# A change to a kernel

A Trainium2 kernel in raw Bass for eight cores. Each change is traced through the code before it is run; then its result is given, and at the end why.

## The inputs

From the reference program:

~~~python
D_MODEL = 2048
BATCH = 4
SEQ = 4096
DEPTH = 1
CONV_WIDTH = D_MODEL // 2
CONV_KERNEL = 31
ATTN_WIDTH = D_MODEL - CONV_WIDTH
N_HEADS = 16
HEAD_DIM = ATTN_WIDTH // N_HEADS
MIX_WIDTH = CONV_WIDTH + ATTN_WIDTH
DILATED_PATTERNS = ((128, 1), (512, 4), (2048, 16))
SPLITS = (CONV_WIDTH, CONV_WIDTH, CONV_WIDTH, ATTN_WIDTH, ATTN_WIDTH, ATTN_WIDTH, ATTN_WIDTH)
IN_WIDTH = sum(SPLITS)
SPLIT_POINTS = tuple(int(i) for i in np.cumsum(SPLITS)[:-1])
RMS_EPS = 1e-6
LN_EPS = 1e-5
MASK_VALUE = -1e30
def setup_inputs(seed: int = 0) -> dict:
    key = jax.random.key(seed)
    ks = jax.random.split(key, 13)
    f32 = jnp.float32
    nrm = lambda k, shape, scale: jax.random.normal(k, shape, f32) * scale
    return {
        "x": nrm(ks[0], (BATCH, SEQ, D_MODEL), 1.0),
        "norm_g": 1.0 + nrm(ks[1], (DEPTH, D_MODEL), 0.02),
        "w_in": nrm(ks[2], (DEPTH, D_MODEL, IN_WIDTH), D_MODEL ** -0.5),
        "conv_w": nrm(ks[3], (DEPTH, CONV_KERNEL, CONV_WIDTH), CONV_KERNEL ** -0.5),
        "conv_b": nrm(ks[4], (DEPTH, CONV_WIDTH), 0.01),
        "conv_norm_g": 1.0 + nrm(ks[5], (DEPTH, CONV_WIDTH), 0.02),
        "conv_norm_b": nrm(ks[6], (DEPTH, CONV_WIDTH), 0.01),
        "conv_pw_w": nrm(ks[7], (DEPTH, CONV_WIDTH, CONV_WIDTH), CONV_WIDTH ** -0.5),
        "conv_pw_b": nrm(ks[8], (DEPTH, CONV_WIDTH), 0.01),
        "q_norm_g": 1.0 + nrm(ks[9], (DEPTH, HEAD_DIM), 0.02),
        "k_norm_g": 1.0 + nrm(ks[10], (DEPTH, HEAD_DIM), 0.02),
        "w_out": nrm(ks[11], (DEPTH, MIX_WIDTH, D_MODEL), MIX_WIDTH ** -0.5),
    }
~~~

## The kernel

This version passes the check below. Parts that the changes do not touch are left out, as marked.

~~~python
import numpy as np
import ml_dtypes
from contextlib import ExitStack
import concourse.bass as bass
import concourse.mybir as mybir
from concourse.bass_utils import run_bass_kernel_spmd
F32 = mybir.dt.float32
BF16 = mybir.dt.bfloat16
ALU = mybir.AluOpType
AF = mybir.ActivationFunctionType
D = 2048
S = 4096
NB = 4
TPC = 2048
TB = 1024
IN_W = 7168
COL = dict(val=0, glu=1024, gate=2048, q=3072, k=4096, v=5120, bg=6144)
RMS_EPS = 1e-6
LN_EPS = 1e-5
SB_BASE = 16512
SB_END = 229344
NVT = 45
def by_place(ap):
    return ap.rearrange("p (r j) -> p r j", r=16)
def in_time(ap):
    return ap.rearrange("p (r j) -> p j r", r=16)
def by_time(ap):
    return ap.rearrange("p (j r) -> p r j", r=16)
def sl(start, count, step=1):
    return slice(start, start + (count - 1) * step + 1, step)
class Signal:
    def __init__(self, sem, step, known):
        self.sem, self.step, self.known = sem, step, known
        self.n, self.values = 0, {}
    def tick(self, *key):
        self.n += self.step
        self.values[key] = self.n
        return self.sem, self.step
    def at(self, *key):
        return self.sem, self.known.get(key, 1)
    def now(self):
        return self.sem, self.n
class Signals:
    def __init__(self, nc, es, known):
        self.nc, self.es, self.known, self.all = nc, es, known, {}
    def make(self, name, step=1):
        s = Signal(self.es.enter_context(self.nc.semaphore(name)), step, self.known.get(name, {}))
        self.all[name] = s
        return s
    def table(self):
        return {n: s.values for n, s in self.all.items()}
class Psum:
    def __init__(self, sg, known):
        self.full_sem = [sg.make(f"psum_full{u}").sem for u in range(12)]
        self.free_sem = [sg.make(f"psum_free{u}").sem for u in range(12)]
        self.before, self.place, self.known = [None] * 8, {}, known
        self.uses = [0] * 12
    def take(self, key, unit):
        banks = (unit,) if unit < 8 else (2 * unit - 16, 2 * unit - 15)
        held = {self.before[b] for b in banks if self.before[b]}
        self.uses[unit] += 1
        self.place[key] = (unit, self.uses[unit])
        for b in banks:
            self.before[b] = self.place[key]
        return [(self.free_sem[u], n) for u, n in sorted(held)]
    def unit(self, key):
        return (self.place.get(key) or self.known[key])[0]
    def filled(self, key):
        return self.full_sem[self.unit(key)], 1
    def freed(self, key):
        return self.free_sem[self.unit(key)], 1
    def full(self, key):
        unit, n = self.known.get(key, (8, 1))
        return self.full_sem[unit], n
    def done(self, key):
        unit, n = self.known.get(key, (8, 1))
        return self.free_sem[unit], n
class Mem:
    def __init__(self, nc):
        self.nc, self.n = nc, 0
    def at(self, name, shape, dt, off):
        self.n += 1
        size = int(np.prod(shape[1:])) * (2 if dt == BF16 else 4)
        end = off + (size + 31) // 32 * 32
        assert end <= SB_END, (name, end)
        return self.nc.alloc_sbuf_tensor_at(f"{name}_{self.n}", list(shape), dt, offset=off), end
def build_once(known, known_units):
    nc = bass.Bass("TRN2", target_bir_lowering=False)
    dt_in = lambda name, shape, dt=F32: nc.dram_tensor(name, list(shape), dt, kind="ExternalInput").ap()
# ... lines 90 to 93 left out
    vecq_d = dt_in("vecq", [128, 3, 32])
    pwb_d = dt_in("pwb", [128, 8])
    qkg_d = dt_in("qkg", [128, 2])
    pw_d = dt_in("pw", [1024, 1024])
    w_out = dt_in("w_out", [D, D])
    flag_d = dt_in("flag", [128, 1])
# ... lines 100 to 104 left out
    out_d = nc.dram_tensor("out", [TPC, D], F32, kind="ExternalOutput").ap()
    kT_s = nc.dram_tensor("kT_s", [8, 128, 2 * TPC], BF16, kind="Internal").ap()
    v_s = nc.dram_tensor("v_s", [8, 2, 256, 8, 132], BF16, kind="Internal").ap()
    h_s = nc.dram_tensor("h_s", [128, 16, TB], BF16, kind="Internal").ap()
    u_s = nc.dram_tensor("u_s", [2, 4, 32, 4, 264], BF16, kind="Internal").ap()
    sw_s = nc.dram_tensor("sw_s", [2, 4, 32, 4, 256], BF16, kind="Internal").ap()
    d_s = nc.dram_tensor("d_s", [4, 1, TB], F32, kind="Internal").ap()
    es = ExitStack()
    sg = Signals(nc, es, known)
    P = Psum(sg, known_units)
    mem = Mem(nc)
    pos = SB_BASE
    def keep(name, shape, dt):
        nonlocal pos
        t, pos = mem.at(name, shape, dt, pos)
        return t
# ... lines 121 to 126 left out
    mixT = keep("mixT", [128, 16, TB], BF16)
    ident = keep("ident", [128, 128], BF16)
    onesbd = keep("onesbd", [128, 128], BF16)
    onesq = keep("onesq", [128, 128], BF16)
    identq = keep("identq", [128, 32], BF16)
    taps = keep("taps", [128, 8, 144], BF16)
    vecq = keep("vecq", [128, 3, 32], F32)
    vec05 = keep("vec05", [128, 2, 32], F32)
    vec025 = keep("vec025", [128, 2, 32], F32)
    pwb05 = keep("pwb05", [128, 8], F32)
    qkg = keep("qkg", [128, 2], F32)
    flag = keep("flag", [128, 1], F32)
    u_tail = keep("u_tail", [128, 8, 4, 8], BF16)
    arena = pos
    wkv3 = mem.at("wkv3", [128, 16, 512], BF16, SB_END - 16384)[0]
    htail = mem.at("htail", [128, 16, 32], BF16, SB_END - 16384 - 1024)[0]
    wkv = wbuf + [wkv3]
    masks = mem.at("masks", [128, 4, 1024], BF16, SB_END - 8192)[0]
    def region(specs, start):
        out, p = {}, start
        for name, count, shape, dt in specs:
            ts = []
            for i in range(count):
                t, p = mem.at(name + (str(i) if count > 1 else ""), shape, dt, p)
                ts.append(t)
            out[name] = ts if count > 1 else ts[0]
        return out, p
    NORM_SPEC = [("xt", 3, [128, D], F32), ("xn", 2, [128, D], BF16), ("gbt", 1, [128, D], F32), ("ss", 2, [128, 1], F32),
                 ("rs", 2, [128, 1], F32)]
    KV_SPEC = [("vnat", 1, [128, 8, 8, 2, 66], BF16), ("ksq", 2, [128, TB], BF16), ("kln", 2, [128, TB], F32),
               ("kTo", 2, [128, TB], BF16)]
    kvb, p0 = region(KV_SPEC, arena)
    nb, p1 = region(NORM_SPEC, p0)
    assert p1 <= SB_END - 16384 - 1024
    cvy, py = region([("y", 1, [128, 32, 256], F32)], arena)
    y = cvy["y"]
    gth, pe_ = mem.at("gth", [128, TB], F32, py)
    cvb, pc = region([("ybf", 2, [128, 4, 256], BF16), ("ysq", 2, [128, 4, 256], BF16), ("th", 1, [128, TB], F32),
                      ("ubf", 2, [128, 4, 264], BF16), ("us", 2, [128, 4, 264], BF16), ("wt", 2, [128, 144, 32], BF16)], pe_)
    lnb, pl = region([("th2", 2, [128, 4, 256], F32), ("vp", 2, [128, 4, 256], F32), ("mean", 1, [128, 256], F32),
                      ("tmp", 1, [128, 256], F32), ("rstd", 1, [128, 256], F32), ("swb", 2, [128, 4, 256], BF16),
                      ("swT", 1, [128, 8, TB], BF16)], pe_)
    qb, pq = region([("qsq", 2, [128, TB], BF16), ("qln", 1, [128, TB], F32)], pl)
    assert max(pc, pq) <= SB_END - 8192
    atb, pa = region([("bth", 1, [128, TB], F32), ("inv", 1, [128, TB], F32), ("den", 2, [128, 2, 8], F32),
                      ("rden", 2, [128, 2, 8], F32)], arena)
    otb, _ = region([("xr", 6, [128, 512], F32), ("ot", 4, [128, 512], F32)], pa)
    atb2, pa = region([("kTw", 2, [128, 3 * TB], BF16), ("vt", 2, [128, NVT, 132], BF16), ("pt", 6, [128, 1024], BF16),
# ... lines 175 to 177 left out
    PP = [nc.alloc_psum_tensor(f"PP{i}", [128, 1024], F32) for i in range(4)]
    PPb = [t.bitcast(BF16) for t in PP]
    def bank(b):
        return PP[b // 2][:, (b % 2) * 512:(b % 2) * 512 + 512]
    def bank_bf(b):
        return PPb[b // 2][:, (b % 2) * 1024:(b % 2) * 1024 + 1024].rearrange("p (c t) -> p c t", c=8)
    def pair(key):
        return PP[P.unit(key) - 8]
    ident_in = sg.make("ident_in", 16)
    consts_in = sg.make("consts_in", 16)
    vec05_made = sg.make("vec05_made")
    masks_in = sg.make("masks_in", 16)
    kv_w_in = [sg.make(f"kv_w_in{i}", 16) for i in range(4)]
    w_in_slot = [sg.make(f"w_in{i}", 16) for i in range(3)]
    x_in = [sg.make(f"x_in{i}", 16) for i in range(3)]
    gb_in = sg.make("gb_in", 16)
    s0_ss = sg.make("s0_ss")
# ... lines 195 to 202 left out
    h_stored = sg.make("h_stored", 16)
# ... lines 204 to 213 left out
    stat_added = sg.make("stat_added")
    var_made = sg.make("var_made")
    rstd_ln = sg.make("rstd_ln")
    rstd_made = sg.make("rstd_made")
    y_centred = sg.make("y_centred")
    y_scaled = sg.make("y_scaled")
    th2_made = sg.make("th2_made")
    vp_made = sg.make("vp_made")
    sw_stored = sg.make("sw_stored", 16)
    sw_in = sg.make("sw_in", 16)
    swish_made = sg.make("swish_made")
    gth_made = sg.make("gth_made")
    k_in = [sg.make(f"k_in{i}", 16) for i in range(2)]
    vt_in = [sg.make(f"vt_in{i}", 16) for i in range(2)]
    qsq_made = sg.make("qsq_made")
    qexp_made = sg.make("qexp_made")
    gate_tanh = sg.make("gate_tanh")
    mask_made = sg.make("mask_made")
# ... lines 232 to 248 left out
    def weight(stage, blk, kind, i=0):
        n = order[stage, blk, kind, i]
        return (wpw if kind == "pw" else wbuf)[n % 3], w_in_slot[n % 3].at(n), n
    ORDER = (0, 1, 3, 2)
    HOF = {0: hTB, 1: hTA, 3: hTB, 2: hTA}
# ... lines 254 to 266 left out
    def norm_act(e):
        for it in range(34):
            if it >= 2:
                n = it - 2
                blk, tt = ORDER[n // 8], n % 8
                if n in (16, 24):
                    e.wait_ge(*P.full(("k", ORDER[n // 8 - 2], 7)))
                if n == 24:
                    e.wait_ge(*htail_made.at())
                key = ("tr", n, 0)
                e.wait_ge(*P.full(key))
                e.copy(out=HOF[blk][:, 0:8, tt * 128:tt * 128 + 128], in_=bank_bf(P.unit(key))).then_inc(*P.freed(key))
            if it < 32:
                i = it % 2
                e.wait_ge(*x_in[it % 3].at(it))
                if it >= 2:
                    e.wait_ge(*P.full(("tr", it - 2, 1)))
                e.activation(out=nb["xn"][i][:], in_=nb["xt"][it % 3][:], func=AF.Square,
                             accum_out=nb["ss"][i][:]).then_inc(*s0_ss.tick(it))
                e.wait_ge(*s0_ss.now())
                e.activation(out=nb["rs"][i][:], in_=nb["ss"][i][:], func=AF.Ln, bias=RMS_EPS,
                             scale=1.0 / D).then_inc(*s0_ln.tick(it))
                e.wait_ge(*s0_ln.now())
                e.activation(out=nb["rs"][i][:], in_=nb["rs"][i][:], func=AF.Exp, scale=-0.5).then_inc(*s0_rs.tick(it))
            yield
    def norm_dve(e):
        e.wait_ge(*gb_in.at())
        for it in range(34):
            if it >= 2:
# ... lines 296 to 302 left out
                e.wait_ge(*P.full(key))
                e.tensor_copy(out=HOF[blk][:, 8:16, tt * 128:tt * 128 + 128], in_=bank_bf(P.unit(key))).then_inc(*P.freed(key))
            if 1 <= it <= 32:
                n = it - 1
                e.wait_ge(*s0_rs.at(n))
                e.scalar_tensor_tensor(out=nb["xn"][n % 2][:], in0=nb["xt"][n % 3][:], scalar=nb["rs"][n % 2][:],
                                       in1=nb["gbt"][:], op0=ALU.mult, op1=ALU.mult).then_inc(*s0_xn.tick(n))
            yield
    def norm_pe(e):
# ... lines 312 to 325 left out
    def norm_steps(bg, i, slot):
        if slot % 2 if 0 < i < 3 else i == 0 and slot % 2 == 0:
            next(bg, None)
    def first_steps(bg, cb, tt):
        if tt < 7 if cb == 0 else tt % 2:
            next(bg, None)
    def v_order(i):
        return [(cb, tt) for cb in range(2) for tt in range(8)] if i == 0 else [(cb, tt) for tt in range(8) for cb in range(2)]
    def kv_pe(e, i, bg):
        blk = ORDER[i]
        H = HOF[blk]
# ... lines 337 to 339 left out
        for n, (cb, tt) in enumerate(v_order(i)):
            e.wait_ge(*P.done(("tr", 8 * i + tt, 0)))
            e.wait_ge(*P.done(("tr", 8 * i + tt, 1)))
            if i == 0 and tt == 0:
                e.wait_ge(*kv_w_in[cb].at())
# ... lines 345 to 355 left out
        def proj(hp, half):
            key = ("k", blk, hp)
            if half == 0:
                if i == 0 and hp % 4 == 0:
                    e.wait_ge(*kv_w_in[2 + hp // 4].at())
                for s in P.take(key, 8 + hp % 2):
                    e.wait_ge(*s)
            for c in range(16):
                m = e.matmul(pair(key)[:, half * 512:half * 512 + 512], lhsT=wkv[2 + hp // 4][:, c, (hp % 4) * 128:(hp % 4) * 128 + 128],
                             rhs=H[:, c, half * 512:half * 512 + 512], start=(c == 0), stop=(c == 15))
            if half == 1:
                m.then_inc(*P.filled(key))
# ... lines 368 to 385 left out
    def kv_act(e, i, bg):
        blk = ORDER[i]
        if i == 0:
            for _ in range(3):
                next(bg)
        for cb, tt in v_order(i):
            if i == 0:
                first_steps(bg, cb, tt)
            elif cb == 0:
                norm_steps(bg, i, tt)
            if cb == 0:
                if tt == 0 and i:
                    e.wait_ge(*v_stored.at(ORDER[i - 1]))
                key = ("v", blk, 0, tt)
                e.wait_ge(*P.full(key))
                e.copy(out=kvb["vnat"][:, 0:4, tt, :, 0:64],
                       in_=bank(P.unit(key)).rearrange("p (g h e) -> p g h e", h=2, e=64)).then_inc(*P.freed(key))
        for hp in range(8):
            key, kn, j = ("k", blk, hp), ("kn", blk, hp), hp % 2
            e.wait_ge(*P.full(key))
            if hp >= 2:
                e.wait_ge(*P.full(("kn", blk, hp - 2)))
            e.activation(out=kvb["ksq"][j][:], in_=pair(key)[:], func=AF.Square).then_inc(*ksq_made.tick(blk, hp))
            norm_steps(bg, i, 8 + hp)
            e.wait_ge(*P.full(kn))
            if hp >= 2:
                e.wait_ge(*P.done(("k", blk, hp - 2)))
            elif i:
                e.wait_ge(*P.done(("k", ORDER[i - 1], hp + 6)))
            e.activation(out=kvb["kln"][j][:].rearrange("p (j r) -> p j r", r=16), in_=in_time(pair(kn)[:]), func=AF.Ln,
                         bias=RMS_EPS, scale=1.0 / 64).then_inc(*P.freed(kn))
            e.wait_ge(*P.done(kn))
            e.activation(out=kvb["kln"][j][:], in_=kvb["kln"][j][:], func=AF.Exp, scale=-0.5).then_inc(*kexp_made.tick(blk, hp))
    def kv_dve(e, i, bg):
        blk = ORDER[i]
        vnat = kvb["vnat"]
        ones_v = vnat[:].rearrange("p g t h e -> p (g t h) e")[:, :, 64:66]
        if i == 0:
            for _ in range(3):
                next(bg)
        for cb, tt in v_order(i):
            if i == 0:
                first_steps(bg, cb, tt)
            elif cb == 0:
                norm_steps(bg, i, tt)
            if cb == 1:
                if tt == 0 and i:
                    e.wait_ge(*v_stored.at(ORDER[i - 1]))
                if tt == 0 and i in (0, 2):
                    e.memset(ones_v, 1.0).then_inc(*(ones_set.tick(2) if i else ones_set.tick(0, 0)))
                if tt == 0 and i == 0:
                    e.wait_ge(*consts_in.at())
                    e.wait_ge(*ones_set.now())
                    e.tensor_scalar(out=ones_v, in0=ones_v, scalar1=flag[:, 0:1], scalar2=None,
                                    op0=ALU.mult).then_inc(*ones_set.tick(0))
                key = ("v", blk, 1, tt)
                e.wait_ge(*P.full(key))
                e.tensor_copy(out=vnat[:, 4:8, tt, :, 0:64],
                              in_=bank(P.unit(key)).rearrange("p (g h e) -> p g h e", h=2, e=64)).then_inc(*P.freed(key))
        for hp in range(8):
            key, j = ("k", blk, hp), hp % 2
            norm_steps(bg, i, 8 + hp)
            e.wait_ge(*kexp_made.at(blk, hp))
            if hp >= 2:
                e.wait_ge(*k_stored[j].at(blk, hp - 2))
            elif i:
                e.wait_ge(*k_stored[j].at(ORDER[i - 1], hp + 6))
            e.scalar_tensor_tensor(out=kvb["kTo"][j][:].rearrange("p (j r) -> p j r", r=16), in0=in_time(pair(key)[:]),
                                   scalar=qkg[:, 1:2], in1=kvb["kln"][j][:].rearrange("p (j r) -> p j r", r=16),
                                   op0=ALU.mult, op1=ALU.mult).then_inc(*P.freed(key))
        if i == 1:
            for q in range(4):
                m = e.tensor_copy(out=htail[:, :, 8 * q:8 * q + 8].rearrange("p c (j s) -> p c j s", s=4),
                                  in_=hTA[:].rearrange("p c (s q j) -> p q c j s", q=4, j=64)[:, q, :, 62:64])
            m.then_inc(*htail_made.tick())
    def kv_sp(e, i, bg):
        blk = ORDER[i]
# ... lines 463 to 465 left out
        for cb, tt in v_order(i):
# ... lines 467 to 470 left out
            if i == 2 and cb == 0:
                for half in range(2):
                    e.wait_ge(*P.done(("tr", 23, half)))
                e.dma_start(out=h_s[:, 2 * tt:2 * tt + 2], in_=hTB[:, 2 * tt:2 * tt + 2]
                            ).then_inc(*(h_stored.tick() if tt == 7 else h_stored.tick(tt)))
        e.wait_ge(*ones_set.at(i // 2 * 2))
        for cb, tt in v_order(i):
            e.wait_ge(*P.done(("v", blk, cb, tt)))
        for h in range(2):
            e.dma_start(out=v_s[:, h, blk * 64:blk * 64 + 64].rearrange("g j t e -> j g (t e)"),
                        in_=kvb["vnat"][64 * h:64 * h + 64].rearrange("p g t h e -> p g (t h e)")
                        ).then_inc(*(v_stored.tick(blk) if h else v_stored.tick(blk, 0)))
        for hp in range(8):
            norm_steps(bg, i, 8 + hp)
            e.wait_ge(*P.done(("k", blk, hp)))
            e.dma_start(out=kT_s[hp, :, blk * TB:(blk + 1) * TB],
                        in_=kvb["kTo"][hp % 2][:]).then_inc(*k_stored[hp % 2].tick(blk, hp))
    def of_phase(ap, q):
        return ap.rearrange("p (s q j) -> p q j s", q=4, j=64)[:, q]
    def by_steps(ap):
        return ap.rearrange("p (j s) -> p s j", s=4)
    def conv_pe(e, blk):
        def proj(kind, c, u):
            wb, w_ok, n = weight("conv", blk, kind, c // 4)
            e.wait_ge(*w_ok)
            key = (kind, blk, c)
            for s in P.take(key, u):
                e.wait_ge(*s)
            for half in range(2):
                for ck in range(16):
                    m = e.matmul(pair(key)[:, half * 512:half * 512 + 512], lhsT=wb[:, ck, (c % 4) * 128:(c % 4) * 128 + 128],
                                 rhs=hTA[:, ck, half * 512:half * 512 + 512], start=(ck == 0), stop=(ck == 15))
            m.then_inc(*P.filled(key))
            w_last[n] = key
        def halo(wi):
            for kind, name, b in (("hv", "val", 4), ("hg", "glu", 5)):
                wb, w_ok, n = weight("conv", blk, name, wi)
                e.wait_ge(*w_ok)
                key = (kind, wi)
                for s in P.take(key, b):
                    e.wait_ge(*s)
                for j in range(4):
                    for ck in range(16):
                        m = e.matmul(bank(b)[:, 32 * j:32 * j + 32], lhsT=wb[:, ck, j * 128:(j + 1) * 128],
                                     rhs=htail[:, ck, :], start=(ck == 0), stop=(ck == 15))
                m.then_inc(*P.filled(key))
        def conv(c):
            key = ("cv", blk, c)
            for s in P.take(key, 10):
                e.wait_ge(*s)
            e.wait_ge(*u_in[c % 2].at(blk, c))
            e.wait_ge(*wt_made.at(blk, c))
            wt = cvb["wt"][c % 2][:].rearrange("k (x p) c -> k x (p c)", p=4)
            for g in range(4):
                for d in range(9):
                    m = e.matmul(pair(key)[:, 256 * g:256 * g + 256], lhsT=wt[:, 9 * g + d, :],
                                 rhs=cvb["us"][c % 2][:, g, 8 - d:264 - d], start=(d == 0), stop=(d == 8))
            m.then_inc(*P.filled(key))
        def stats(c):
            for kind, tile, ok, b in (("S", "ybf", ybf_made, 6), ("Q", "ysq", ysq_made, 7)):
# ... lines 531 to 567 left out
        for co in range(8):
# ... lines 569 to 577 left out
    def conv_act(e, blk):
        if blk == 2:
            e.wait_ge(*v_stored.at(2))
            e.wait_ge(*k_stored[0].at(2, 6))
            e.wait_ge(*k_stored[1].at(2, 7))
        else:
            e.wait_ge(*mixb_made.at(2, 7, 1))
        def squares(c):
            e.wait_ge(*P.done(("cv", blk, c)))
            if c >= 2:
                e.wait_ge(*stat_added.at(blk, c - 2))
            e.copy(out=cvb["ybf"][c % 2][:], in_=y[:, 4 * c:4 * c + 4, :]).then_inc(*ybf_made.tick(blk, c))
            e.activation(out=cvb["ysq"][c % 2][:], in_=y[:, 4 * c:4 * c + 4, :], func=AF.Square).then_inc(*ysq_made.tick(blk, c))
        def gate(c):
            e.wait_ge(*P.full(("gate", blk, c)))
            if c:
                e.wait_ge(*P.done(("gate", blk, c - 1)))
            e.activation(out=gth[:], in_=pair(("gate", blk, c))[:], func=AF.Tanh, scale=0.5).then_inc(*gth_made.tick(blk, c))
        for c in range(8):
            if c:
                e.wait_ge(*u_made.at(blk, c - 1))
            if blk == 2 and c % 4 == 0:
                wi = c // 4
                e.wait_ge(*P.full(("hg", wi)))
                e.activation(out=cvb["th"][:, 0:128], in_=bank(5)[:, 0:128], func=AF.Tanh, scale=0.5).then_inc(*P.freed(("hg", wi)))
                e.wait_ge(*P.done(("hv", wi)))
            e.wait_ge(*P.full(("glu", blk, c)))
            e.activation(out=cvb["th"][:], in_=pair(("glu", blk, c))[:], func=AF.Tanh,
                         scale=0.5).then_inc(*P.freed(("glu", blk, c)))
            if c:
                squares(c - 1)
        gate(0)
        gate(1)
        squares(7)
        gate(2)
        e.wait_ge(*P.done(("Q", blk)))
        e.activation(out=lnb["rstd"][:], in_=lnb["tmp"][:], func=AF.Ln, bias=LN_EPS).then_inc(*rstd_ln.tick(blk))
        e.wait_ge(*rstd_ln.now())
        e.activation(out=lnb["rstd"][:], in_=lnb["rstd"][:], func=AF.Exp, scale=-0.5).then_inc(*rstd_made.tick(blk))
        for c in range(8):
            i = c % 2
            if c >= 2:
                e.wait_ge(*swish_made.at(blk, c - 2))
            e.wait_ge(*y_scaled.at(blk, c))
            for g in range(4):
                n = 4 * c + g
                m = e.activation(out=lnb["th2"][i][:, g, :], in_=y[:, n, :], func=AF.Tanh, scale=vec05[:, 0, n:n + 1],
                                 bias=vec05[:, 1, n:n + 1])
            m.then_inc(*th2_made.tick(blk, c))
            for g in range(4):
                n = 4 * c + g
                m = e.activation(out=lnb["vp"][i][:, g, :], in_=y[:, n, :], func=AF.Identity, scale=vec025[:, 0, n:n + 1],
                                 bias=vec025[:, 1, n:n + 1])
            m.then_inc(*vp_made.tick(blk, c))
            if c < 5:
                gate(3 + c)
    def conv_dve(e, blk):
        if blk == 2:
            e.wait_ge(*v_stored.at(2))
            e.wait_ge(*k_stored[0].at(2, 6))
            e.wait_ge(*k_stored[1].at(2, 7))
        def tap_weights(c):
            if c >= 2:
                e.wait_ge(*P.full(("cv", blk, c - 2)))
            e.tensor_tensor(out=cvb["wt"][c % 2][:], in0=identq[:].unsqueeze(1).to_broadcast([128, 144, 32]),
                            in1=taps[:, c, :].unsqueeze(2).to_broadcast([128, 144, 32]), op=ALU.mult).then_inc(*wt_made.tick(blk, c))
        def taken(c):
            e.wait_ge(*P.full(("cv", blk, c)))
            e.tensor_tensor(out=y[:, 4 * c:4 * c + 4, :], in0=pair(("cv", blk, c))[:].rearrange("p (g j) -> p g j", g=4),
                            in1=vecq[:, 0, 4 * c:4 * c + 4].unsqueeze(2).to_broadcast([128, 4, 256]),
                            op=ALU.add).then_inc(*P.freed(("cv", blk, c)))
        if blk == 2:
            e.wait_ge(*taps_made.at())
        tap_weights(0)
        tap_weights(1)
        def gated(c):
            e.wait_ge(*gth_made.at(blk, c))
            e.scalar_tensor_tensor(out=mixT[:, c, :], in0=gth[:], scalar=1.0, in1=pair(("gate", blk, c))[:],
                                   op0=ALU.add, op1=ALU.mult).then_inc(*P.freed(("gate", blk, c)))
        for c in range(8):
            ub = cvb["ubf"][c % 2]
            if blk == 2 and c % 4 == 0:
                wi = c // 4
                e.wait_ge(*P.done(("hg", wi)))
                e.wait_ge(*P.full(("hv", wi)))
                e.scalar_tensor_tensor(out=u_tail[:, c:c + 4].rearrange("p c q i -> p (c q i)"), in0=cvb["th"][:, 0:128],
                                       scalar=1.0, in1=bank(4)[:, 0:128], op0=ALU.add, op1=ALU.mult).then_inc(*P.freed(("hv", wi)))
            if c >= 2:
                e.wait_ge(*u_stored.at(blk, c - 2))
            elif blk == 3:
                e.wait_ge(*u_stored.at(2, c + 6))
            if blk == 2:
                e.wait_ge(*P.done(("hv", c // 4)))
            else:
                e.wait_ge(*u_made.at(2, c))
            e.tensor_copy(out=ub[:, :, 0:8], in_=u_tail[:, c])
            e.wait_ge(*P.done(("glu", blk, c)))
            for q in range(4):
                m = e.scalar_tensor_tensor(out=ub[:, q, 8:264].rearrange("p (j s) -> p j s", s=4), in0=of_phase(cvb["th"][:], q),
                                           scalar=1.0, in1=of_phase(pair(("val", blk, c))[:], q), op0=ALU.add, op1=ALU.mult)
                if q == 2:
                    m.then_inc(*u_made.tick(blk, c, 0))
            m.then_inc(*P.freed(("val", blk, c)))
            e.wait_ge(*P.done(("val", blk, c)))
            e.tensor_copy(out=u_tail[:, c], in_=ub[:, :, 256:264]).then_inc(*u_made.tick(blk, c))
            if c == 1 and blk == 3:
                for n in range(4):
                    e.wait_ge(*ot_out[n].at(2, 28 + n))
            if c:
                taken(c - 1)
            if 1 <= c < 7:
                tap_weights(c + 1)
        if blk == 2:
            e.wait_ge(*h_stored.at())
        gated(0)
        gated(1)
        taken(7)
        gated(2)
        mean, rstd, tmp = lnb["mean"], lnb["rstd"], lnb["tmp"]
        e.wait_ge(*P.full(("S", blk)))
        e.wait_ge(*P.full(("Q", blk)))
        e.tensor_scalar(out=mean[:], in0=bank(6)[:, 0:256], scalar1=1.0 / 1024, scalar2=None,
                        op0=ALU.mult).then_inc(*P.freed(("S", blk)))
        e.wait_ge(*P.done(("S", blk)))
        e.tensor_tensor(out=tmp[:], in0=mean[:], in1=mean[:], op=ALU.mult).then_inc(*var_made.tick(blk))
        e.wait_ge(*var_made.now())
        e.scalar_tensor_tensor(out=tmp[:], in0=bank(7)[:, 0:256], scalar=1.0 / 1024, in1=tmp[:], op0=ALU.mult,
                               op1=ALU.subtract).then_inc(*P.freed(("Q", blk)))
        def each(ap):
            return ap[:].unsqueeze(1).to_broadcast([128, 4, 256])
        def scaled(c):
            yc = y[:, 4 * c:4 * c + 4, :]
            e.tensor_tensor(out=yc, in0=yc, in1=each(mean), op=ALU.subtract).then_inc(*y_centred.tick(blk, c))
            e.wait_ge(*y_centred.now())
            if c == 0:
                e.wait_ge(*rstd_made.at(blk))
            e.tensor_tensor(out=yc, in0=yc, in1=each(rstd), op=ALU.mult).then_inc(*y_scaled.tick(blk, c))
        scaled(0)
        for c in range(8):
            i = c % 2
            if c < 7:
                scaled(c + 1)
            e.wait_ge(*vp_made.at(blk, c))
            e.wait_ge(*th2_made.at(blk, c))
            if c >= 2:
                e.wait_ge(*sw_stored.at(blk, c - 2))
            e.scalar_tensor_tensor(out=lnb["swb"][i][:], in0=lnb["th2"][i][:], scalar=1.0, in1=lnb["vp"][i][:], op0=ALU.add,
                                   op1=ALU.mult).then_inc(*swish_made.tick(blk, c))
            if c < 5:
                gated(3 + c)
    def pw_dve(e, blk):
        for c in range(8):
            e.wait_ge(*P.done(("gate", blk, c)))
        for co in range(8):
            key = ("pw", blk, co)
            e.wait_ge(*P.full(key))
            for q in range(4):
                out = mixT[:, co, :].rearrange("p (s q j) -> p q s j", q=4, j=64)[:, q]
                m = e.scalar_tensor_tensor(out=out, in0=by_steps(pair(key)[:, 256 * q:256 * q + 256]), scalar=pwb05[:, co:co + 1],
                                           in1=out, op0=ALU.add, op1=ALU.mult)
            m.then_inc(*P.freed(key))
    def conv_sp(e, blk):
        for c in range(8):
            us = cvb["us"][c % 2]
            e.wait_ge(*u_made.at(blk, c))
            if c >= 2:
                e.wait_ge(*u_in[c % 2].at(blk, c - 2))
            elif blk == 3:
                e.wait_ge(*u_in[c % 2].at(2, c + 6))
            e.dma_start(out=u_s[c % 2].rearrange("g c q j -> (g c) q j"), in_=cvb["ubf"][c % 2][:]).then_inc(*u_stored.tick(blk, c))
            e.wait_ge(*u_stored.now())
            if c >= 2:
                e.wait_ge(*P.full(("cv", blk, c - 2)))
            for q in range(4):
                e.dma_start(out=us[32 * q:32 * q + 32], in_=u_s[c % 2, :, :, q, :].rearrange("g c j -> c g j")
                            ).then_inc(*(u_in[c % 2].tick(blk, c) if q == 3 else u_in[c % 2].tick(blk, c, q)))
        for c in range(8):
            e.wait_ge(*swish_made.at(blk, c))
            if c >= 2:
                e.wait_ge(*sw_in.at(blk, c - 2))
            elif blk == 3:
                e.wait_ge(*sw_in.at(2, c + 6))
            e.dma_start(out=sw_s[c % 2].rearrange("q c g j -> (q c) g j"), in_=lnb["swb"][c % 2][:]).then_inc(*sw_stored.tick(blk, c))
            e.wait_ge(*sw_stored.now())
            for g in range(4):
                e.dma_start(out=lnb["swT"][32 * g:32 * g + 32, c, :].rearrange("p (q j) -> p q j", q=4),
                            in_=sw_s[c % 2, :, :, g, :].rearrange("q c j -> c q j")
                            ).then_inc(*(sw_in.tick(blk, c) if g == 3 else sw_in.tick(blk, c, g)))
# ... lines 766 to 794 left out
    def q_act(e, blk, hp):
        key, qn, i = ("q", blk, hp), ("qn", blk, hp), hp % 2
        e.wait_ge(*P.full(key))
        if hp >= 2:
            e.wait_ge(*P.full(("qn", blk, hp - 2)))
        e.activation(out=qb["qsq"][i][:], in_=pair(key)[:], func=AF.Square).then_inc(*qsq_made.tick(blk, hp))
        e.wait_ge(*P.full(qn))
        if hp:
            e.wait_ge(*P.done(("q", blk, hp - 1)))
        e.activation(out=qb["qln"][:], in_=pair(qn)[:], func=AF.Ln, bias=RMS_EPS, scale=1.0 / 64).then_inc(*P.freed(qn))
        e.wait_ge(*P.done(qn))
        e.activation(out=qb["qln"][:], in_=qb["qln"][:], func=AF.Exp, scale=-0.5).then_inc(*qexp_made.tick(blk, hp))
    def q_dve(e, blk, hp):
        key = ("q", blk, hp)
        e.wait_ge(*qexp_made.at(blk, hp))
        e.scalar_tensor_tensor(out=mixT[:, 8 + hp, :], in0=pair(key)[:], scalar=qkg[:, 0:1], in1=qb["qln"][:],
                               op0=ALU.mult, op1=ALU.mult).then_inc(*P.freed(key))
    NSTEP = 48
    LAG = 2
    def step_of(k):
        return k // 6, k % 6 // 3, (2, 1, 0)[k % 3]
    def queries(ap, c):
        return ap.rearrange("p (s c v j) -> p c s v j", s=4, c=2, v=2)[:, c]
    def sums(ap):
        return ap.rearrange("p (s v j) -> p s v j", s=4, v=2)
# ... lines 820 to 834 left out
    def attn_pe(e, blk):
        def scores(k):
# ... lines 837 to 842 left out
            if k == 0:
                e.wait_ge(*P.done(("q", blk, 6)))
                e.wait_ge(*P.done(("q", blk, 7)))
            last = [None, None]
            for at in units(c, pat):
# ... lines 848 to 873 left out
        def gate(k):
            hp, part = k // 6, k % 6
            half = part // 3
            wb, w_ok, n = weight("attn", blk, "bg", hp // 4)
            key = ("bg", blk, hp, half)
            if part % 3 == 0:
                e.wait_ge(*w_ok)
                for s in P.take(key, 6 + half):
                    e.wait_ge(*s)
            for c in ((0, 1, 2, 3, 4, 5), (6, 7, 8, 9, 10), (11, 12, 13, 14, 15))[part % 3]:
                m = e.matmul(bank(6 + half), lhsT=wb[:, c, (hp % 4) * 128:(hp % 4) * 128 + 128],
                             rhs=hTA[:, c, half * 512:half * 512 + 512], start=(c == 0), stop=(c == 15))
            if part % 3 == 2:
                m.then_inc(*P.filled(key))
                w_last[n] = key
# ... lines 889 to 894 left out
    def acc_of(hp, h):
        return atb["acc"][hp % 2 * 2 + h]
    def half_of(ap, c):
        return ap.rearrange("p (s c x) -> p c s x", s=4, c=2)[:, c]
# ... lines 899 to 967 left out
    def attn_sp(e, blk):
        e0 = blk * TB
        lo = e0 - 2 * TB
        def load_k(hp):
            e.dma_start(out=atb["kTw"][hp % 2][:], in_=kT_s[hp, :, lo:e0 + TB]).then_inc(*k_in[hp % 2].tick(blk, hp))
        def rows_of(hp, first, count):
            return v_s[hp].rearrange("h j t e -> h (j t) e")[:, first // 2:(first + count) // 2, :]
        def load_v16(hp):
            vt, sig = atb["vt"][hp % 2], vt_in[hp % 2]
            e.dma_start(out=vt[:, 21:37].rearrange("p (h t) e -> p h (t e)", h=2),
                        in_=rows_of(hp, lo, 2 * TB).rearrange("h (p t) e -> p h (t e)", t=8)).then_inc(*sig.tick(blk, hp, 5))
            e.dma_start(out=vt[:, 37:45].rearrange("p (h t) e -> p h (t e)", h=2),
                        in_=rows_of(hp, e0, TB).rearrange("h (p t) e -> p h (t e)", t=4)).then_inc(*sig.tick(blk, hp, 6))
        def load_v4(hp):
            vt, sig = atb["vt"][hp % 2], vt_in[hp % 2]
            for h in range(2):
                e.dma_start(out=vt[:, 9:21].rearrange("p (m h t) e -> p h m (t e)", m=3, h=2)[:, h],
                            in_=rows_of(hp, e0 - 512, 1536)[h].rearrange("(m p t) e -> p m (t e)", m=3, t=2)
                            ).then_inc(*sig.tick(blk, hp, 1 + h))
        def load_v1(hp):
            vt, sig = atb["vt"][hp % 2], vt_in[hp % 2]
            for h in range(2):
                e.dma_start(out=vt[sl(h, 64, 2), 0:9], in_=rows_of(hp, e0 - 128, 1152)[h].rearrange("(t p) e -> p t e", p=64)
                            ).then_inc(*(sig.tick(blk, hp) if h else sig.tick(blk, hp, 0)))
        e.wait_ge(*swish_made.at(blk, 7))
        if blk == 2:
            e.dma_start(out=masks[:], in_=masks_d).then_inc(*masks_in.tick())
# ... lines 995 to 1003 left out
        for hp in range(8):
# ... lines 1005 to 1015 left out
            for h in range(2):
                e.wait_ge(*P.done(("o", blk, hp, h, 1)))
                row = 64 - h
                e.dma_start(out=atb["den"][i][:, h, :], in_=acc_of(hp, h)[row:row + 1, :].rearrange("o (p x) -> o p x", x=8)
# ... lines 1020 to 1025 left out
            if hp:
                e.wait_ge(*mixb_made.at(blk, hp - 1, 1))
            e.wait_ge(*den_out.now())
            for h in range(2):
                e.dma_start(out=atb["inv"][64 * h:64 * h + 64, :], in_=d_s[2 * i + h].partition_broadcast(64)
# ... lines 1031 to 1055 left out
    def out_dve(e, blk):
        for n in range(32):
            key = ("out", blk, n)
            e.wait_ge(*xr_in[n % 6].at(blk, n))
            if n >= 4:
                e.wait_ge(*ot_out[n % 4].at(blk, n - 4))
            e.wait_ge(*P.full(key))
            e.tensor_tensor(out=otb["ot"][n % 4][:], in0=bank(n % 6), in1=otb["xr"][n % 6][:],
                            op=ALU.add).then_inc(*P.freed(key))
    def out_act(e, blk):
        for n in range(32):
            e.wait_ge(*P.done(("out", blk, n)))
            for h in range(2):
                rows = sl((blk - 2) * TB + 2 * (n % 8) + h, 64, 16)
                key = (blk, n) if h else (blk, n, 0)
                e.dma_start(out=out_d[rows, n // 8 * 512:n // 8 * 512 + 512],
                            in_=otb["ot"][n % 4][64 * h:64 * h + 64, :]).then_inc(*ot_out[n % 4].tick(*key))
    def out_sp(e, blk):
        for h in range(2):
            e.wait_ge(*P.full(("s", blk, 47, h)))
        for n in range(32):
            if n >= 6:
                e.wait_ge(*P.done(("out", blk, n - 6)))
            for h in range(2):
                rows = sl(blk * TB + 2 * (n % 8) + h, 64, 16)
# ... lines 1081 to 1089 left out
    with es, nc.Block() as block:
        @block.tensor
        def _(e):
            e.wait_ge(*ident_in.at())
            norm = norm_pe(e)
            for i in range(4):
                kv_pe(e, i, norm)
            for blk in (2, 3):
                conv_pe(e, blk)
                q_pe(e, blk)
                pw_pe(e, blk)
                attn_pe(e, blk)
                out_pe(e, blk)
        @block.scalar
        def _(e):
            e.dma_start(out=ident[:], in_=ident_d).then_inc(*ident_in.tick())
            for n, (dst, src) in enumerate(((onesbd, onesbd_d), (onesq, onesq_d), (identq, identq_d),
                                            (vecq, vecq_d), (pwb05, pwb_d), (qkg, qkg_d), (flag, flag_d))):
                e.dma_start(out=dst[:], in_=src).then_inc(*(consts_in.tick() if n == 6 else consts_in.tick(n)))
            norm = norm_act(e)
            for i in range(4):
                kv_act(e, i, norm)
            e.wait_ge(*vec05_made.at())
            for blk in (2, 3):
                conv_act(e, blk)
                for hp in range(8):
                    q_act(e, blk, hp)
                attn_act(e, blk)
                out_act(e, blk)
        @block.vector
        def _(e):
            norm = norm_dve(e)
            for i in range(4):
                kv_dve(e, i, norm)
                if i == 0:
                    e.wait_ge(*consts_in.at())
                    e.tensor_scalar(out=pwb05[:], in0=pwb05[:], scalar1=0.5, scalar2=None, op0=ALU.mult).then_inc(*vec05_made.tick(0))
                    e.tensor_scalar(out=vec025[:], in0=vecq[:, 1:3, :], scalar1=0.25, scalar2=None, op0=ALU.mult).then_inc(*vec05_made.tick(1))
                    e.tensor_scalar(out=vec05[:], in0=vecq[:, 1:3, :], scalar1=0.5, scalar2=None, op0=ALU.mult).then_inc(*vec05_made.tick())
                    e.wait_ge(*vec05_made.now())
                    e.wait_ge(*taps_in.at())
                    e.tensor_scalar(out=taps[:], in0=taps[:], scalar1=0.5, scalar2=None, op0=ALU.mult).then_inc(*taps_made.tick())
            for blk in (2, 3):
                conv_dve(e, blk)
                for hp in range(8):
                    q_dve(e, blk, hp)
                pw_dve(e, blk)
                attn_dve(e, blk)
                out_dve(e, blk)
        @block.gpsimd
        def _(e):
            for n, kind in enumerate(("v", "v", "k", "k")):
                if n:
                    e.wait_ge(*x_in[2 * n % 3].at(2 * n))
                first = COL[kind] + n % 2 * 512
                e.dma_start(out=wkv[n][:], in_=w_in[:, first:first + 512].rearrange("(c p) n -> p c n", p=128)
                            ).then_inc(*kv_w_in[n].tick())
            e.dma_start(out=taps[:], in_=taps_d).then_inc(*taps_in.tick())
            for n, (stage, blk, kind, i) in enumerate(loads):
                if n < 2:
                    e.wait_ge(*P.full(("v", 2, n, 7)))
                elif n == 2:
                    e.wait_ge(*P.full(("k", 2, 3)))
                else:
                    e.wait_ge(*P.full(w_last[n - 3]))
                if kind == "pw":
                    dst, src = wpw[n % 3], pw_d
                elif kind == "out":
                    dst, src = wbuf[n % 3], w_out[:, i * 512:i * 512 + 512]
                else:
                    dst, src = wbuf[n % 3], w_in[:, COL[kind] + i * 512:COL[kind] + i * 512 + 512]
                e.dma_start(out=dst[:], in_=src.rearrange("(c p) n -> p c n", p=128)).then_inc(*w_in_slot[n % 3].tick(n))
        @block.sync
        def _(e):
            norm = norm_sp(e)
            next(norm)
            for i in range(4):
                kv_sp(e, i, norm)
            for blk in (2, 3):
                conv_sp(e, blk)
                attn_sp(e, blk)
                out_sp(e, blk)
            for n in range(4):
                e.wait_ge(*ot_out[n].at(2, 28 + n))
                e.wait_ge(*ot_out[n].at(3, 28 + n))
    return nc, sg.table(), P.place
def build_program():
    _, known, units = build_once({}, {})
    return build_once(known, units)[0]
def _masks():
# ... lines 1180 to 1194 left out
    for c in range(2):
        places = np.array([4 * (u // 2) + 2 * c + u % 2 for u in range(8)])
        r8, j8 = np.repeat(places, 8)[None, :], np.tile(np.arange(8), 8)[None, :]
        r16, j16 = np.repeat(places, 16)[None, :], np.tile(np.arange(16), 8)[None, :]
# ... lines 1199 to 1203 left out
def _taps(w):
    a = np.zeros((4, 32, 8, 4, 9, 4), np.float32)
    wg = w.reshape(31, 8, 4, 32)
    for q in range(4):
        for d in range(9):
            for p in range(4):
                k = 30 - (4 * d + p - q)
                if 0 <= k <= 30:
                    a[q, :, :, :, d, p] = wg[k].transpose(2, 0, 1)
    return np.ascontiguousarray(a.reshape(128, 8, 144))
def _consts():
    bf = ml_dtypes.bfloat16
    onesbd = np.zeros((128, 128), np.float32)
    onesbd[:64, :64] = 1
    onesbd[64:, 64:] = 1
    return dict(masks=_masks().astype(bf), ident=np.eye(128, dtype=np.float32).astype(bf),
                onesbd=onesbd.astype(bf), onesq=np.kron(np.eye(4, dtype=np.float32), np.ones((32, 32), np.float32)).astype(bf),
                identq=np.tile(np.eye(32, dtype=np.float32), (4, 1)).astype(bf))
def kernel(x, norm_g, w_in, conv_w, conv_b, conv_norm_g, conv_norm_b, conv_pw_w, conv_pw_b,
# ... lines 1223 to 1225 left out
    cq = lambda v: np.tile(f(v)[0].reshape(32, 32).T, (4, 1))
    cm = lambda v: np.ascontiguousarray(f(v)[0].reshape(8, 128).T)
    shared = dict(
# ... lines 1229 to 1231 left out
        vecq=np.ascontiguousarray(np.stack([cq(conv_b), cq(conv_norm_g), cq(conv_norm_b)], axis=1)),
        pwb=cm(conv_pw_b),
        qkg=np.ascontiguousarray(np.stack([np.tile(f(q_norm_g)[0], 2), np.tile(f(k_norm_g)[0], 2)], axis=1)),
# ... lines 1235 to 1255 left out
~~~

## The check

Each version is built for the chip and then run in the instruction-level simulator with its race detector on. The run must end, and the outputs must be finite and agree with the reference within bounds. A version can fail by a data race, a semaphore race, a deadlock, NaN or inf, wrong values, a read of memory that it has not written, or a refusal by the build. The simulator fills memory that was never written with NaN and refuses most reads of bytes that still belong to an earlier tile.

## Change 1, to the kernel above

~~~diff
--- before.py
+++ after.py
@@ -131,9 +131,7 @@
     identq = keep("identq", [128, 32], BF16)
     taps = keep("taps", [128, 8, 144], BF16)
     vecq = keep("vecq", [128, 3, 32], F32)
-    vec05 = keep("vec05", [128, 2, 32], F32)
-    vec025 = keep("vec025", [128, 2, 32], F32)
-    pwb05 = keep("pwb05", [128, 8], F32)
+    pwb = keep("pwb", [128, 8], F32)
     qkg = keep("qkg", [128, 2], F32)
     flag = keep("flag", [128, 1], F32)
     u_tail = keep("u_tail", [128, 8, 4, 8], BF16)
@@ -160,12 +158,11 @@
     assert p1 <= SB_END - 16384 - 1024
     cvy, py = region([("y", 1, [128, 32, 256], F32)], arena)
     y = cvy["y"]
-    gth, pe_ = mem.at("gth", [128, TB], F32, py)
     cvb, pc = region([("ybf", 2, [128, 4, 256], BF16), ("ysq", 2, [128, 4, 256], BF16), ("th", 1, [128, TB], F32),
-                      ("ubf", 2, [128, 4, 264], BF16), ("us", 2, [128, 4, 264], BF16), ("wt", 2, [128, 144, 32], BF16)], pe_)
-    lnb, pl = region([("th2", 2, [128, 4, 256], F32), ("vp", 2, [128, 4, 256], F32), ("mean", 1, [128, 256], F32),
+                      ("ubf", 2, [128, 4, 264], BF16), ("us", 2, [128, 4, 264], BF16), ("wt", 2, [128, 144, 32], BF16)], py)
+    lnb, pl = region([("mean", 1, [128, 256], F32),
                       ("tmp", 1, [128, 256], F32), ("rstd", 1, [128, 256], F32), ("swb", 2, [128, 4, 256], BF16),
-                      ("swT", 1, [128, 8, TB], BF16)], pe_)
+                      ("swT", 1, [128, 8, TB], BF16)], py + 16384)
     qb, pq = region([("qsq", 2, [128, TB], BF16), ("qln", 1, [128, TB], F32)], pl)
     assert max(pc, pq) <= SB_END - 8192
     atb, pa = region([("bth", 1, [128, TB], F32), ("inv", 1, [128, TB], F32), ("den", 2, [128, 2, 8], F32),
@@ -185,7 +182,6 @@
         return PP[P.unit(key) - 8]
     ident_in = sg.make("ident_in", 16)
     consts_in = sg.make("consts_in", 16)
-    vec05_made = sg.make("vec05_made")
     masks_in = sg.make("masks_in", 16)
     kv_w_in = [sg.make(f"kv_w_in{i}", 16) for i in range(4)]
     w_in_slot = [sg.make(f"w_in{i}", 16) for i in range(3)]
@@ -217,12 +213,9 @@
     rstd_made = sg.make("rstd_made")
     y_centred = sg.make("y_centred")
     y_scaled = sg.make("y_scaled")
-    th2_made = sg.make("th2_made")
-    vp_made = sg.make("vp_made")
     sw_stored = sg.make("sw_stored", 16)
     sw_in = sg.make("sw_in", 16)
     swish_made = sg.make("swish_made")
-    gth_made = sg.make("gth_made")
     k_in = [sg.make(f"k_in{i}", 16) for i in range(2)]
     vt_in = [sg.make(f"vt_in{i}", 16) for i in range(2)]
     qsq_made = sg.make("qsq_made")
@@ -590,9 +583,7 @@
             e.activation(out=cvb["ysq"][c % 2][:], in_=y[:, 4 * c:4 * c + 4, :], func=AF.Square).then_inc(*ysq_made.tick(blk, c))
         def gate(c):
             e.wait_ge(*P.full(("gate", blk, c)))
-            if c:
-                e.wait_ge(*P.done(("gate", blk, c - 1)))
-            e.activation(out=gth[:], in_=pair(("gate", blk, c))[:], func=AF.Tanh, scale=0.5).then_inc(*gth_made.tick(blk, c))
+            e.activation(out=mixT[:, c, :], in_=pair(("gate", blk, c))[:], func=AF.Silu).then_inc(*P.freed(("gate", blk, c)))
         for c in range(8):
             if c:
                 e.wait_ge(*u_made.at(blk, c - 1))
@@ -606,6 +597,8 @@
                          scale=0.5).then_inc(*P.freed(("glu", blk, c)))
             if c:
                 squares(c - 1)
+        if blk == 2:
+            e.wait_ge(*h_stored.at())
         gate(0)
         gate(1)
         squares(7)
@@ -617,18 +610,13 @@
         for c in range(8):
             i = c % 2
             if c >= 2:
-                e.wait_ge(*swish_made.at(blk, c - 2))
+                e.wait_ge(*sw_stored.at(blk, c - 2))
             e.wait_ge(*y_scaled.at(blk, c))
             for g in range(4):
                 n = 4 * c + g
-                m = e.activation(out=lnb["th2"][i][:, g, :], in_=y[:, n, :], func=AF.Tanh, scale=vec05[:, 0, n:n + 1],
-                                 bias=vec05[:, 1, n:n + 1])
-            m.then_inc(*th2_made.tick(blk, c))
-            for g in range(4):
-                n = 4 * c + g
-                m = e.activation(out=lnb["vp"][i][:, g, :], in_=y[:, n, :], func=AF.Identity, scale=vec025[:, 0, n:n + 1],
-                                 bias=vec025[:, 1, n:n + 1])
-            m.then_inc(*vp_made.tick(blk, c))
+                m = e.activation(out=lnb["swb"][i][:, g, :], in_=y[:, n, :], func=AF.Silu, scale=vecq[:, 1, n:n + 1],
+                                 bias=vecq[:, 2, n:n + 1])
+            m.then_inc(*swish_made.tick(blk, c))
             if c < 5:
                 gate(3 + c)
     def conv_dve(e, blk):
@@ -650,10 +638,6 @@
             e.wait_ge(*taps_made.at())
         tap_weights(0)
         tap_weights(1)
-        def gated(c):
-            e.wait_ge(*gth_made.at(blk, c))
-            e.scalar_tensor_tensor(out=mixT[:, c, :], in0=gth[:], scalar=1.0, in1=pair(("gate", blk, c))[:],
-                                   op0=ALU.add, op1=ALU.mult).then_inc(*P.freed(("gate", blk, c)))
         for c in range(8):
             ub = cvb["ubf"][c % 2]
             if blk == 2 and c % 4 == 0:
@@ -687,12 +671,7 @@
                 taken(c - 1)
             if 1 <= c < 7:
                 tap_weights(c + 1)
-        if blk == 2:
-            e.wait_ge(*h_stored.at())
-        gated(0)
-        gated(1)
         taken(7)
-        gated(2)
         mean, rstd, tmp = lnb["mean"], lnb["rstd"], lnb["tmp"]
         e.wait_ge(*P.full(("S", blk)))
         e.wait_ge(*P.full(("Q", blk)))
@@ -712,19 +691,8 @@
             if c == 0:
                 e.wait_ge(*rstd_made.at(blk))
             e.tensor_tensor(out=yc, in0=yc, in1=each(rstd), op=ALU.mult).then_inc(*y_scaled.tick(blk, c))
-        scaled(0)
         for c in range(8):
-            i = c % 2
-            if c < 7:
-                scaled(c + 1)
-            e.wait_ge(*vp_made.at(blk, c))
-            e.wait_ge(*th2_made.at(blk, c))
-            if c >= 2:
-                e.wait_ge(*sw_stored.at(blk, c - 2))
-            e.scalar_tensor_tensor(out=lnb["swb"][i][:], in0=lnb["th2"][i][:], scalar=1.0, in1=lnb["vp"][i][:], op0=ALU.add,
-                                   op1=ALU.mult).then_inc(*swish_made.tick(blk, c))
-            if c < 5:
-                gated(3 + c)
+            scaled(c)
     def pw_dve(e, blk):
         for c in range(8):
             e.wait_ge(*P.done(("gate", blk, c)))
@@ -733,7 +701,7 @@
             e.wait_ge(*P.full(key))
             for q in range(4):
                 out = mixT[:, co, :].rearrange("p (s q j) -> p q s j", q=4, j=64)[:, q]
-                m = e.scalar_tensor_tensor(out=out, in0=by_steps(pair(key)[:, 256 * q:256 * q + 256]), scalar=pwb05[:, co:co + 1],
+                m = e.scalar_tensor_tensor(out=out, in0=by_steps(pair(key)[:, 256 * q:256 * q + 256]), scalar=pwb[:, co:co + 1],
                                            in1=out, op0=ALU.add, op1=ALU.mult)
             m.then_inc(*P.freed(key))
     def conv_sp(e, blk):
@@ -1104,12 +1072,12 @@
         def _(e):
             e.dma_start(out=ident[:], in_=ident_d).then_inc(*ident_in.tick())
             for n, (dst, src) in enumerate(((onesbd, onesbd_d), (onesq, onesq_d), (identq, identq_d),
-                                            (vecq, vecq_d), (pwb05, pwb_d), (qkg, qkg_d), (flag, flag_d))):
+                                            (vecq, vecq_d), (pwb, pwb_d), (qkg, qkg_d), (flag, flag_d))):
                 e.dma_start(out=dst[:], in_=src).then_inc(*(consts_in.tick() if n == 6 else consts_in.tick(n)))
             norm = norm_act(e)
             for i in range(4):
                 kv_act(e, i, norm)
-            e.wait_ge(*vec05_made.at())
+            e.wait_ge(*consts_in.at())
             for blk in (2, 3):
                 conv_act(e, blk)
                 for hp in range(8):
@@ -1123,10 +1091,6 @@
                 kv_dve(e, i, norm)
                 if i == 0:
                     e.wait_ge(*consts_in.at())
-                    e.tensor_scalar(out=pwb05[:], in0=pwb05[:], scalar1=0.5, scalar2=None, op0=ALU.mult).then_inc(*vec05_made.tick(0))
-                    e.tensor_scalar(out=vec025[:], in0=vecq[:, 1:3, :], scalar1=0.25, scalar2=None, op0=ALU.mult).then_inc(*vec05_made.tick(1))
-                    e.tensor_scalar(out=vec05[:], in0=vecq[:, 1:3, :], scalar1=0.5, scalar2=None, op0=ALU.mult).then_inc(*vec05_made.tick())
-                    e.wait_ge(*vec05_made.now())
                     e.wait_ge(*taps_in.at())
                     e.tensor_scalar(out=taps[:], in0=taps[:], scalar1=0.5, scalar2=None, op0=ALU.mult).then_inc(*taps_made.tick())
             for blk in (2, 3):
~~~

### Trace

1. The diff, in its order.
- `vec05`, `vec025` go; `pwb05` becomes `pwb`.
- `gth`, `th2`, `vp` go; `cvb` starts at `py`, `lnb` at `py + 16384`, and `qb` follows `lnb`.
- Signals `vec05_made`, `th2_made`, `vp_made`, `gth_made` go.
- `gate(c)` on ScalarE writes `mixT[:, c, :]` with `AF.Silu` and frees the gate's PSUM unit; `h_stored` is now waited there.
- ScalarE writes `swb` directly and ticks `swish_made`, waiting `sw_stored`.
- VectorE loses `gated`, the swish product and its `h_stored` wait, and runs `scaled(0..7)`.
- `pw_dve` reads `pwb`; ScalarE waits `consts_in`; the three scaling instructions (0.5, 0.25, 0.5) go.

2. Arithmetic. The old gate gave (tanh(x/2)+1)·x = 2·silu(x). The old `swb` gave (tanh(v/2)+1)·v/4 = silu(v)/2, and the bias was halved. The product was (½·pw + ½·b)·2·silu. Now it is (pw + b)·silu, with `vecq[:, 1]` as scale and `vecq[:, 2]` as bias. These are equal. The halved `taps` compensate the doubled `u` and stay halved. No missing factor is found.

3. Bytes relative to `py`. Sizes: `ybf` 0–4096, `ysq` –8192, `th` –12288, `ubf` –16512, `us` –20736, `wt` –39168. `lnb`: `mean` 16384–17408, `tmp` –18432, `rstd` –19456, `swb` –23552, `swT` –39936, then `qsq` –44032 and `qln` –48128. The old `th2` plus `vp` were 16384 bytes, so `mean` keeps its distance from the start of `cvb`. Everything is 4096 bytes lower, and the limits are easier.

4. Does `mean` damage `ubf[1]` (its last 128 bytes) or `us[0]`? VectorE writes `mean` after `taken(7)`, which waits `P.full(("cv", blk, 7))`. That convolution waited `u_in(7)`, whose DMAs followed `e.wait_ge(*u_stored.now())`. Both buffers are spent by then.

5. `swb` spans 19456–23552, over `us[1]` and `wt[0]`, and its writer is now ScalarE. Who orders that engine behind PE? `e.wait_ge(*y_scaled.at(blk, c))`: VectorE reaches `y_scaled` only after `taken(7)`. For c=0 and c=1 that suffices. At c=2, `swb[0]` is reused after `sw_stored.at(blk, 0)`; at c=7, `swb[1]` after `sw_stored(5)`. Only the last of the four activations ticks `swish_made`; the Trainium skill's PSUM page states that ScalarE's queue is strict FIFO, so that tick covers g=0..2.

6. Does the in-place `y` work lose an ordering? `scaled(c)` subtracts, ticks `y_centred`, waits `y_centred.now()`, and multiplies; the c=0 trip waits `rstd_made`. ScalarE reads slice c only after tick c+1 of `y_scaled`. VectorE running ahead touches slice c+1 only. The earlier `squares` reads of `y` precede the statistics matmuls, whose `full` VectorE waited for. At c=7 nothing further is written.

7. VectorE formerly waited for `th2_made` and `vp_made` before leaving `conv_dve`. What now stops it from going ahead? `q_dve` waits `qexp_made(blk, 0)`, which ScalarE issues after `conv_act`. `pw_dve` waits all eight `P.done(("gate", blk, c))`. No early reuse follows.

8. `mixT` in block 2. The stores to `h_s` read `hTB`, and the allocation lines of the h tiles are left out. The old wait on `h_stored` preceded VectorE's first `mixT` write; now it stands before `gate(0)` on ScalarE. VectorE's writes to `mixT[:, 8 + hp, :]` come after `qexp_made`, so they inherit that wait. PE reads of block 3's h: `kv_act` waited `P.full(("k", 3, hp))` for each hp.

9. `mixT` in block 3. Old writes came from VectorE after its own `out_dve`. Is ScalarE behind block 2's output matmuls? `out_act` waits `P.done(("out", blk, n))` for n=0..31, and each was freed by VectorE after `P.full(key)`. The attention's own writes are covered by the `mixb_made.at(2, 7, 1)` wait.

10. PSUM release. Each gate key still has one `filled` and one `freed`, the latter from ScalarE. `take` makes PE wait for the previous holder before filling, so releases of one unit by different engines stay in sequence. ScalarE is the sole reader of the gate pair.

11. Is there a cycle? ScalarE's gate order is unchanged: 0, 1, `squares(7)`, 2, then 3+c. It no longer waits for VectorE inside the gate. At c=2 it waits `sw_stored(0)`, issued by SP after `swish_made(0)`; SP then waits only its own DMAs. VectorE's `scaled` waits `rstd_made` and itself. PE's gates are freed along a shorter chain. `h_stored` comes from stores of i=2, long issued. No loop is formed on the printed lines.

12. Shifted overlaps with the earlier stage. From `arena`, `cvb` starts at 32768 while `kTo[1]` ends at 33280, so `ybf[0]` now overlaps 512 bytes of it. Both `conv_act` and `conv_dve` wait `k_stored[1].at(2, 7)`. `wt` at 53504 covers more of `xt[2]`; VectorE read that after `s0_rs`, which follows ScalarE's Square, and has since waited `P.full` of the transposes that PE issued behind its `s0_xn` tick. `th` at 40960 covers `xt[0]` and `xt[1]`, whose readers precede the last `xn` and its transposes.

13. Overlaps with attention. If `atb2` starts at `pa` = 8448 (its start argument is left out), `kTw` ends at 20736, `vt` at 44544, `pt` at 56832. SP loads after `swish_made(blk, 7)`, when `y`, `ybf`, `ysq`, `th` are spent. `pt` now meets `swT`'s first 512 bytes; PE runs `pw_pe` before `attn_pe`, so scores' `full` follows the reads of `swT`. The skill's TensorE page says matmuls complete in program order. In block 3, `wt` over `pt` is written after `out_dve` waited for matmuls later than every `pt` read. Buffers in the left-out lines 175 to 177 are not judged.

14. Operands. `vecq[:, 1, n:n + 1]` is a `[128, 1]` fp32 pointer, PSUM is read as fp32, and bf16 goes to SBUF. The ScalarE page lists `Silu`. `vecq` is loaded before `e.wait_ge(*consts_in.at())`, which asks for all seven DMAs, 112. `pwb` is read on VectorE after its own `consts_in` wait in i=0. No removed name remains in printed code.

15. Weighing: no fault has been met. The riskiest new access is ScalarE's write of `mixT` in both blocks; `e.wait_ge(*h_stored.at())` closes block 2 and `e.wait_ge(*P.done(("out", blk, n)))` closes block 3. Left-out buffers and the simulator's support of `Silu` are the residual doubt. The forecast is a pass.

Verdict before the run: it passes the check (chance of passing: 83 in 100).

### Result

The version passed the check.

## Why change 1 passed

A near version failed with a data race:

~~~text
RaceCondition: Single-core race (core 0)
READ(swT_57_99) without proper synchronization with prior op WRITE(vt1_80_122) that updates vt_in1 to 16, but this READ only waited on vt_in1 >= 0. The prior op is SDMA packets on HWDGE queue of SP (qSPDynamicHW) engines 0,1,2,3,4,5,6,7,8,9,10,11,12,13,14,15 (#202 on engine 0).
Prior Instruction I-16401 :  SP DMACopy out=[dt.bfloat16@vt1_80_122_set+2772:[[5940, 128], [1056, 2], [1, 1056]]] in=[dt.bfloat16@v_s_set+540672:[[1056, 128], [270336, 2], [1, 1056]]] queue=qSPDynamicHW mode=Copy oob_is_err=True cce_op=AluOpType.bypass single_packet=False ant_dge_precooked=True  update:S[vt_in1]+=16
[cut]
~~~

From that version to this one:

~~~diff
--- before.py
+++ after.py
@@ -163,5 +163,5 @@
     lnb, pl = region([("mean", 1, [128, 256], F32),
                       ("tmp", 1, [128, 256], F32), ("rstd", 1, [128, 256], F32), ("swb", 2, [128, 4, 256], BF16),
-                      ("swT", 1, [128, 8, TB], BF16)], py)
+                      ("swT", 1, [128, 8, TB], BF16)], py + 16384)
     qb, pq = region([("qsq", 2, [128, TB], BF16), ("qln", 1, [128, TB], F32)], pl)
     assert max(pc, pq) <= SB_END - 8192
~~~

The easiest place to break was the start of `lnb`, which decides where `swT` lies against the attention buffers. Offsets from `arena`, taking `atb2` to start at `pa` = 8448 (that argument is left out): `kTw` ends at 20736, `vt[1]` covers 32640–44520, and `pt` ends at 56832.

With `py`, `swT` covered 39936–56320. The message's DMA writes `vt1` from element 2772, byte 38184, to 42408. It therefore crosses all of `swT`'s c=0 row and part of c=1. Its `v_s` offset 540672 is one `hp` stride, so it is `load_v16(1)` of block 2. The message names only READ(swT); likely this is the pointwise matmul. In the printed lines SP begins attention loads after `swish_made.at(blk, 7)`, which says nothing about `swT`'s readers.

`], py + 16384)` moves `swT` to 56320–72704, 11800 bytes beyond `vt[1]`. Before the change `swT` began at 60416, so distance protected it there too. The `vt` loads now land on `y`, `ybf`, `ysq` and `th`, which are spent by `swish_made.at(blk, 7)`. Of the attention buffers whose sizes are printed, only `pt` still meets `swT`, by 512 bytes; its writer is left out, and step 13 takes its first use to follow PE work after `pw_pe`. The place of `acc`, which the printed `acc_of` uses, is left out too, so its distance from `swT` is not shown. The rule comes from the message: a DMA's write and another engine's read of the same bytes need an ordering wait.

On a chip. No chip run of this version is shown, and a pass in the simulator leaves that open.

The trace in hindsight. The forecast was right. Step 13 decided it: its offsets put `vt` at 20736–44544 and `swT` from 56320, leaving, among the buffers it could place, only the 512-byte overlap with `pt`. It rested on the left-out start of `atb2`; the near message fits that layout. Step 15 called ScalarE's `mixT` write the riskiest access; the near run points to `swT` instead.

Step 6, "touches slice c+1 only", is false: after `rstd_made`, `scaled` has no wait on ScalarE and may run to slice 7, harmlessly. Step 11, "waits only its own DMAs", is false: SP next waits `swish_made.at(blk, c)`.

The pass settles, for the simulator, the doubts in step 15 about `Silu` and the left-out buffers.

To carry over. When a change moves the start of a region that shares bytes with a later stage, recompute each buffer's end and check that the later stage's DMA loads wait for the readers of every buffer they now cover.
